# A change to a kernel

A Trainium2 kernel in raw Bass. Each change is traced through the code before it is run; then its result is given, and at the end why.

## The inputs

From the reference program:

~~~python
D_MODEL = 1024
BATCH = 1
SEQ = 256
DEPTH = 2
CHUNK = 64
Q_BLOCK = 128
EPS = 1e-6
NEG_INF = -1e30
GM_WIDTH = 512
GM_GROUPS = 4
GM_CH = GM_WIDTH // GM_GROUPS
GM_SPAN = 128
MLA_HEADS = 4
MLA_Q_RANK = 256
MLA_KV_RANK = 128
MLA_NOPE = 128
MLA_ROPE = 64
MLA_V = 128
ROPE_THETA = 10000.0
DIFF_HEADS = 4
DIFF_HEAD = 64
DIFF_V = 2 * DIFF_HEAD
REL_BUCKETS = 32
REL_MAX_DIST = 128
N_BRANCH = 3
BRANCH_WIDTH = 512
FFN_DENSE = 2816
N_EXPERTS = 8
TOP_K = 2
FFN_EXPERT = 3584
N_DENSE = (DEPTH + 1) // 2
N_MOE = DEPTH // 2
A_COLS = 2 * GM_WIDTH
C_Q_COLS = DIFF_HEADS * 2 * DIFF_HEAD
C_K_COLS = DIFF_HEADS * 2 * DIFF_HEAD
C_V_COLS = DIFF_HEADS * DIFF_V
IN_SIZES = (A_COLS, MLA_Q_RANK, MLA_KV_RANK, MLA_ROPE, C_Q_COLS, C_K_COLS, C_V_COLS)
IN_SPLITS = tuple(int(v) for v in np.cumsum(IN_SIZES)[:-1])
IN_WIDTH = int(sum(IN_SIZES))
kernel_name = 'hybrid_gmlp_mla_diffattn_moe_encoder'
~~~

The reference program's inputs, by name, type and shape:

~~~text
x: float32 [1, 256, 1024]
g_mix: float32 [2, 1024]
w_in: float32 [2, 1024, 3008]
gm_ln_g: float32 [2, 512]
gm_ln_b: float32 [2, 512]
gm_w_s: float32 [2, 4, 128, 128]
gm_b_s: float32 [2, 4, 128]
mla_g_cq: float32 [2, 256]
mla_g_ckv: float32 [2, 128]
mla_w_uq: float32 [2, 256, 768]
mla_w_ukv: float32 [2, 128, 1024]
diff_lq1: float32 [2, 64]
diff_lk1: float32 [2, 64]
diff_lq2: float32 [2, 64]
diff_lk2: float32 [2, 64]
diff_g_sub: float32 [2, 128]
rel_bias: float32 [32, 4]
w_gate: float32 [2, 3, 1024, 1024]
b_gate: float32 [2, 3, 1024]
w_branch: float32 [2, 3, 512, 1024]
w_o: float32 [2, 1024, 1024]
g_ffn: float32 [2, 1024]
ffn_w1: float32 [1, 1024, 2816]
ffn_w3: float32 [1, 1024, 2816]
ffn_w2: float32 [1, 2816, 1024]
moe_router: float32 [1, 1024, 8]
moe_w1: float32 [1, 8, 1024, 3584]
moe_w3: float32 [1, 8, 1024, 3584]
moe_w2: float32 [1, 8, 3584, 1024]
g_final: float32 [1024]
~~~

## The kernel

This version passes the check below. Parts that the changes do not touch are left out, as marked.

~~~python
import math
from contextlib import ExitStack
import concourse.bass as bass
from concourse import mybir
F32 = mybir.dt.float32
F32R = mybir.dt.float32r
I32 = mybir.dt.int32
ALU = mybir.AluOpType
ACT = mybir.ActivationFunctionType
AX = mybir.AxisListType
P = 128
TOKENS, D, DEPTH = 256, 1024, 2
NB = TOKENS // P
KD = D // P
# ... lines 15 to 17 left out
HEADS = 4
GM = 512
QR, KVR, NOPE, ROPE, VD = 256, 128, 128, 64, 128
HD = 64
QC = NOPE + ROPE
CW = QR + KVR + ROPE
FD, FE, NE = 2816, 3584, 8
# ... lines 25 to 28 left out
COLS = 32
TILES = P // COLS
SLOT = P
# ... lines 32 to 35 left out
LIGHT, CAP = PLAN.count("L"), 64
# ... lines 37 to 57 left out
def pair_units(p):
    return pair_width(p) // 256
ORDER = [(p, m, q) for p, m in ((0, 0), (0, 1), (1, 0), (1, 1), (0, 2), (2, 0), (2, 1), (1, 2), (3, 0), (3, 1), (2, 2), (3, 2))
# ... lines 61 to 67 stand in the diff
def first_before(n):
    users = [m for m in range(n) if FIRST[m] == FIRST[n]]
    return users[-1] + 1 if users else 0
def early_after(n):
    ends = [last_unit(G_BRS[1]), group_units(G_GATES[5])[0], last_unit(G_GATES[5]), last_unit(G_GATES[5]),
            last_unit(G_BRS[2]), last_unit(G_BRS[3]), last_unit(G_BRS[4])]
    return (DEPTH - 1) * LAYER0_UNITS + ends[n] + RAW
def loads_before(s, n):
    k = n % RING
    if isinstance(s, int) and s == 0:
        return FIRST[:n].count(FIRST[n])
# ... lines 79 to 90 left out
RING, EHI, EHI_WORK = 14, 4, 3
HI_OF = [n % 4 if n < 36 else (n - 36) % 3 for n in range(UNITS)]
# ... lines 93 to 106 left out
G_ROUTE = R_FFN + KD
# ... lines 108 to 110 left out
T_LOW = T_IOTA + SLOT + 1
# ... lines 112 to 119 left out
MIX_UNITS = 34
G_DQ, G_DK, G_C, G_DV, G_V, G_U = range(6)
G_GATES = [6, 7, 8, 9, 10, 13]
G_BRS = [11, 12, 14, 15, 16, 17]
G_O = 18
# ... lines 125 to 132 stand in the diff
        return [MIX_UNITS - 4 + g - G_O, MIX_UNITS - 2 + g - G_O]
    first = sum(1 if i in G_BRS else 2 for i in range(g))
    return [first] if g in G_BRS else [first, first + 1]
def last_unit(g):
    return group_units(g)[-1]
MIX_USES = (
    [(f"D{i}", i % 4) for i in range(8)]
# ... lines 140 to 147 left out
USES = (
# ... lines 149 to 151 left out
def nth_use(key):
    at = [k for k, _ in USES].index(key)
    bank = USES[at][1]
    return bank, sum(b == bank for _, b in USES[:at + 1])
def lambda_init(layer):
    return 0.8 - 0.6 * math.exp(-0.3 * layer)
def encoder(nc, ins, out):
    ctx = ExitStack()
    with ctx:
        arena_bytes = 211456
        base = -(-nc.sbuf_base // 512) * 512 + 1024
        ctx.enter_context(nc.sbuf_tensor("arena", [P, arena_bytes // 4], F32))
        def at(name, offset, shape, dtype=F32):
            size = 4
            for n in shape[1:]:
                size *= n
            assert offset + size <= arena_bytes, name
            return nc.alloc_sbuf_tensor_at(name, shape, dtype, offset=base + offset)
        place = [0]
        def keep(name, shape, dtype=F32):
            size = 4
            for n in shape[1:]:
                size *= n
            t = at(name, place[0], shape, dtype)
            place[0] += -(-size // 32) * 32
            return t
        X = keep("X", [P, NB, D])
# ... lines 179 to 186 stand in the diff
        mmask = keep("mmask", [P, SCORE])
        tab = keep("tab", [P, T_W])
        pcol = keep("pcol", [P, ROWS])
        gsub = keep("gsub", [P, DEPTH])
# ... lines 191 to 202 left out
        place[0] = -(-place[0] // 512) * 512
# ... lines 204 to 207 left out
        raw = [w(f"raw{i}", 8192 * i, [P, 4, 512]) for i in range(RAW)]
        wlo = [w(f"wlo{i}", 8192 * i, [P, 4, 512], F32R) for i in range(RAW)]
        whi = [w(f"whi{i}", 8192 * (RAW + i), [P, 4, 512], F32R) for i in range(HI)]
# ... lines 211 to 262 left out
        rsb = xn[:, 0, 0:TOKENS]
# ... lines 264 to 266 left out
        fsil = w("fsil", o, [P, 4, TOKENS])
        fh = w("fh", o + 4096, [P, 4, TOKENS])
        fhi = [w(f"fhi{i}", o + 8192 + 8192 * i, [P, 4, TOKENS], F32R) for i in range(2)]
        flo = [w(f"flo{i}", o + 12288 + 8192 * i, [P, 4, TOKENS], F32R) for i in range(2)]
# ... lines 271 to 277 stand in the diff
        elo = [w(f"elo{i}", a, [P, 2048], F32R) for i, a in enumerate(at_unit)]
        o += 8192 * (RING - 4)
        extra = {f"E{i}": w(f"extra{i}", 8192 * i, [P, 2048]) for i in range(EHI_WORK)}
        extra["E3"] = at("extra3", over_h, [P, 2048])
        extra["H"] = w("extra4", o, [P, 2048])
        hehi = w("hehi", o, [P, KD, SLOT], F32R)
        helo = w("helo", o + 4096, [P, KD, SLOT], F32R)
        gfin = w("gfin", o, [P, D])
# ... lines 286 to 307 left out
        place[0] = work + o
# ... lines 309 to 339 left out
        place[0] = -(-place[0] // 512) * 512
        ealo = keep("ealo", [P, 8, SLOT], F32R)
        he32 = keep("he32", [P, KD, CAP])
        big = [ctx.enter_context(nc.psum_tensor(f"big{i}", [P, 2, 512], F32)) for i in range(2)]
        small = ctx.enter_context(nc.psum_tensor("small", [P, 4, 512], F32))
        def sem(name):
            return ctx.enter_context(nc.semaphore(name))
# ... lines 347 to 359 left out
        raw_in = [sem(f"raw_in{i}") for i in range(RAW)]
        first_in = sem("first_in")
        first_hi = sem("first_hi")
        hi_ready = sem("hi_ready")
        lo_ready = sem("lo_ready")
        unit_done = sem("unit_done")
        filled = [sem(f"filled{i}") for i in range(4)]
        freed = [sem(f"freed{i}") for i in range(4)]
# ... lines 368 to 379 left out
        norm_lo = sem("norm_lo")
        first_block = sem("first_block")
# ... lines 382 to 407 left out
        gate_sum = sem("gate_sum")
        gate_done = [sem(f"gate_done{i}") for i in range(2)]
        br_read = [sem(f"br_read{i}") for i in range(2)]
# ... lines 411 to 416 stand in the diff
        fhi_ready = sem("fhi_ready")
        flo_ready = sem("flo_ready")
        router_in = sem("router_in")
# ... lines 420 to 428 left out
        extra_in = {n: sem(f"extra_in{n}") for n in EXTRAS if FIRST[n] in ("H", "E3")}
# ... lines 430 to 469 left out
        skew = nc.dram_tensor("skew", [P, HEADS * (2 * TOKENS - 1)], F32, kind="Internal")
# ... lines 471 to 474 left out
        def mixer_unit(l, u):
            g = next(g for g in range(MIX_GROUPS) if u in group_units(g))
            j = group_units(g).index(u)
            if g < 6:
                c0 = (DQ0, DK0, C0, DV0, V0, U0)[g]
                cols = CW if g == G_C else 512
                src = w_in[l, 512 * j:512 * j + 512, c0:c0 + cols]
            elif g in G_GATES:
                n, half = divmod(G_GATES.index(g), 2)
                src = w_gate[l, n, 512 * j:512 * j + 512, 512 * half:512 * half + 512]
            elif g in G_BRS:
                n, half = divmod(G_BRS.index(g), 2)
                src = w_branch[l, n, :, 512 * half:512 * half + 512]
            else:
# ... lines 489 to 510 stand in the diff
        def unit_in(engine, s, n):
            if isinstance(s, int) and s == 0 and n in extra_in:
                engine.wait_ge(extra_in[n], 16)
            elif isinstance(s, int) and s == 0 and n in EXTRAS:
                i = int(FIRST[n][1])
                engine.wait_ge(raw_in[i], 16 * (len(range(i, NU, RAW)) + 1))
            else:
                k = FIRST[n] if isinstance(s, int) and s == 0 else n % RING
# ... lines 519 to 523 left out
        def load_first(engine, n):
            src = ins["experts"][0, n, :, :]
# ... lines 526 to 529 left out
            engine.dma_start(raw_unit(0, n)[:, :], src).then_inc(done, 16)
# ... lines 531 to 541 left out
        def turn_tiles(t):
            p, half = divmod(t, 2)
            part = slice(4 * half, 4 * half + 4)
            hi, lo = hidden_tiles(p)
            return hi[:, part, :], lo[:, part, :]
# ... lines 547 to 553 stand in the diff
            return ap.unsqueeze(axis).to_broadcast(shape)
        block = ctx.enter_context(nc.Block())
        @block.sync
        def _(sp):
            for b in range(NB):
                sp.dma_start(X[:, b, :], ins["x"][0, b * P:(b + 1) * P, :]).then_inc(x_in[b], 16)
            for u in range(NU):
                src, kt, cols = units[u]
                if u == 3:
                    sp.dma_start(tab[:, P:T_W], ins["table"][:, P:T_W]).then_inc(tab_in, 16)
                if u >= RAW:
                    sp.wait_ge(unit_done, u - RAW + 1)
                if u == 0:
# ... lines 567 to 573 stand in the diff
                    if n == 2:
                        sp.wait_ge(br_read[0], 3 * (DEPTH - 1) + 1)
                    elif n == 6:
                        sp.wait_ge(br_read[1], 3 * (DEPTH - 1) + 2)
                    load_first(sp, n)
            for n in range(FIRST_EARLY, UNITS):
                if n == 7:
                    sp.wait_ge(unit_done, group_end(DEPTH - 1, G_BRS[5]))
                elif n == 8:
                    sp.wait_ge(br_read[1], 3 * DEPTH)
                elif n == 9:
                    sp.wait_ge(merged_ready, 4 * DEPTH)
                    sp.wait_ge(freed[3], nth_use((DEPTH - 1, "MT3"))[1])
                elif n == 11:
                    sp.wait_ge(unit_done, NU - 2)
                elif n == 14:
                    sp.wait_ge(unit_done, NU - 1)
                elif n == 16:
                    sp.wait_ge(unit_done, NU)
                elif n == 18:
                    sp.wait_ge(route_pe, 1)
                elif n > 18:
                    sp.wait_ge(eunit_done, first_before(n))
                load_first(sp, n)
            def load_expert(s, e):
                for n in range(UNITS):
                    sp.wait_ge(eunit_done, UNITS * s + (n - RING + 1))
                    src = ins["experts"][bass.ds(e, 1), n, :, :].rearrange("e p n -> p (e n)")
# ... lines 602 to 615 left out
        def _(pool):
            pool.dma_start(rb[:, :], ins["rel_bias"]).then_inc(rel_in, 16)
            pool.dma_start(onehot[:, :], ins["onehot"]).then_inc(rel_in, 16)
            def gate_bias(l):
                bank, n = nth_use((l, "CT1"))
                for i in range(6):
# ... lines 622 to 627 left out
                    part = slice(512 * (i % 2), 512 * (i % 2) + 512)
# ... lines 629 to 640 left out
            for i, name in enumerate(("diff_lq1", "diff_lk1", "diff_lq2", "diff_lk2")):
                src = ins[name].rearrange("(a l) d -> a (l d)", a=1).to_broadcast([P, DEPTH * HD])
# ... lines 643 to 693 left out
        def flat2(ap):
            return ap.rearrange("p a n -> p (a n)")
        @block.scalar
        def _(act):
            split = [0]
            def split_to(n):
                while split[0] <= min(n, NU - 1):
                    u = split[0]
                    _, kt, cols = units[u]
                    act.wait_ge(raw_in[u % RAW], 16 * (u // RAW + 1))
                    if u >= HI:
                        act.wait_ge(unit_done, u - HI + 1)
                    act.activation(whi[u % HI][:, 0:kt, 0:cols], raw[u % RAW][:, 0:kt, 0:cols],
                                   ACT.Copy).then_inc(hi_ready, 1)
                    split[0] += 1
            def turned_hi(n, gain, half):
                for k in range(4 * half, 4 * half + 4):
                    act.wait_ge(norm_turned, 4 * n + k // 2 + 1)
                    act.activation(hhi[:, k, :], norm_place(n, k), ACT.Copy,
                                   scale=pcol[:, gain + k:gain + k + 1]).then_inc(norm_hi, 1)
            def squares_of(n):
                for half in range(2):
                    for b in range(NB if n else 1):
                        if n:
                            act.wait_ge(x_ready, 4 * n - 4 + 2 * half + b + 1)
                        part = slice(512 * half, 512 * half + 512)
# ... lines 720 to 722 left out
            def deviation(n):
                act.wait_ge(var_ready, n + 1)
                act.activation(nsd[:, n, :], nvar[:, n, :], ACT.Sqrt, scale=1.0 / D, bias=eps[:, :]).then_inc(sd_ready, 1)
            def norm(n, gain, u):
                if n == 0:
# ... lines 728 to 733 left out
                    act.activation(whi[0][:, 0:2, :], raw[0][:, 0:2, :], ACT.Copy).then_inc(first_hi, 1)
                    deviation(n)
                    act.wait_ge(raw_in[0], 16)
                    act.activation(whi[0][:, 2:4, :], raw[0][:, 2:4, :], ACT.Copy).then_inc(hi_ready, 1)
# ... lines 738 to 746 left out
            def copy_small(l, use, dst, cols=512):
                bank, n = nth_use((l, use))
                act.wait_ge(filled[bank], n)
                act.activation(dst, small[:, bank, 0:cols], ACT.Copy).then_inc(freed[bank], 1)
            def round_small(l, use, dst, ready, scale=1.0):
# ... lines 752 to 757 stand in the diff
                act.wait_ge(gate_sum, 6 * l + i + 1)
                act.activation(part, part, ACT.Tanh, scale=0.5).then_inc(gate_done[G_GATES[i] % 2], 1)
            def mixer(l):
                u0 = l * LAYER0_UNITS
                norm(2 * l, R_MIX + KD * l, u0)
                split_to(u0 + 4)
                act.wait_ge(unit_done, group_end(l, G_DQ))
                act.activation(flat2(qdT[:, :, :]), flat2(big[0][:, :, :]), ACT.Copy).then_inc(qd_ready, 1)
                split_to(u0 + 8)
                act.wait_ge(unit_done, group_end(l, G_C))
# ... lines 768 to 778 left out
                act.wait_ge(unit_done, group_end(l, G_V))
# ... lines 780 to 836 left out
                for j in range(2):
                    bank, n = nth_use((l, f"AV{j}"))
                    act.wait_ge(freed[bank], n)
# ... lines 840 to 850 left out
                round_small(l, "PV1", flat2(bhi[1][:, 2:4, :]), bh_ready[1])
# ... lines 852 to 854 left out
                round_small(l, "DT0", flat2(bhi[2][:, 0:2, :]), bh_ready[2], gsub[:, l:l + 1])
                round_small(l, "DT1", flat2(bhi[2][:, 2:4, :]), bh_ready[2], gsub[:, l:l + 1])
                gate(l, 5)
# ... lines 858 to 876 stand in the diff
            act.wait_ge(eps_ready, 1)
            mixer(0)
            dense()
            mixer(1)
            def unit_hi(s, n):
# ... lines 882 to 890 left out
                if n == 0:
                    act.activation(ehi[0][:, 0:1024], eraw[0][:, 0:1024], ACT.Copy).then_inc(ehi_begun, 1)
                    act.activation(ehi[0][:, 1024:2048], eraw[0][:, 1024:2048], ACT.Copy).then_inc(ehi_ready, 1)
                    return
                act.activation(ehi[HI_OF[n]][:, :], eraw[n % RING][:, :], ACT.Copy).then_inc(ehi_ready, 1)
# ... lines 896 to 916 left out
            def turned(s, t):
                act.wait_ge(hid_turned, HE * wides_before(s) + t + 1)
                hi, _ = turn_tiles(t)
# ... lines 920 to 1025 left out
        def _(dve):
            steps = [0]
            def own(ins):
                steps[0] += 1
                ins.then_inc(dve_step, 1)
                dve.wait_ge(dve_step, steps[0])
            split = [0]
            def split_to(n):
                while split[0] <= min(n, NU - 1):
                    u = split[0]
                    _, kt, cols = units[u]
                    dve.wait_ge(hi_ready, u + 1)
                    dve.tensor_tensor(wlo[u % RAW][:, 0:kt, 0:cols], raw[u % RAW][:, 0:kt, 0:cols],
                                      whi[u % HI][:, 0:kt, 0:cols].bitcast(F32), ALU.subtract).then_inc(lo_ready, 1)
                    split[0] += 1
# ... lines 1041 to 1056 left out
            def norm(n, gain, u):
                if n == 0:
                    dve.wait_ge(x_in[1], 16)
                    for half in range(2):
                        part = slice(512 * half, 512 * half + 512)
# ... lines 1062 to 1077 left out
            def wait_filled(l, use):
                bank, n = nth_use((l, use))
                dve.wait_ge(filled[bank], n)
                return bank
            def rest_small(l, use, dst, hi, hi_sem, hi_count, scale=1.0):
                bank = wait_filled(l, use)
# ... lines 1084 to 1089 stand in the diff
                dve.tensor_tensor(t1, x1, cos, ALU.mult)
                own(dve.tensor_tensor(t2, x2, sin, ALU.mult))
                own(dve.tensor_tensor(out1, t1, t2, ALU.subtract))
# ... lines 1093 to 1098 left out
            def diff_scores(l, j):
                for i in range(4 * j, 4 * j + 4):
                    bank = wait_filled(l, f"D{i}")
# ... lines 1102 to 1104 left out
                    d.then_inc(freed[bank], 1)
                dve.wait_ge(freed[3], nth_use((l, f"D{4 * j + 3}"))[1])
# ... lines 1107 to 1109 left out
            def unit_lo(s, n):
                dve.wait_ge(ehi_ready, UNITS * wides_before(s) + n + 1)
                dve.tensor_tensor(elo[n % RING][:, :], eraw[n % RING][:, :],
                                  ehi[HI_OF[n]][:, :].bitcast(F32), ALU.subtract).then_inc(elo_ready, 1)
# ... lines 1114 to 1121 left out
            def mixer(l):
                u0 = l * LAYER0_UNITS
                norm(2 * l, R_MIX + KD * l, u0)
                if l == 0:
# ... lines 1126 to 1133 left out
                    for i in range(DEPTH):
                        for j in range(2):
                            part = slice(HD * i, HD * i + HD)
# ... lines 1137 to 1258 left out
                def values(j):
                    bank = wait_filled(l, f"AV{j}")
                    dve.tensor_copy(od[:, 2 * j:2 * j + 2, :, :].rearrange("p h b n -> p (h b n)"),
                                    small[:, bank, :]).then_inc(freed[bank], 1)
                def branch(i):
# ... lines 1264 to 1266 left out
                    dve.wait_ge(unit_done, group_end(l, g))
# ... lines 1268 to 1271 left out
                    part = slice(512 * half, 512 * half + 512)
                    dst = merged[:, :, part] if n == 0 else term[:, :, :]
                    if i > 2:
                        dve.wait_ge(merged_ready, 4 * l + i - 2)
                    dve.scalar_tensor_tensor(dst, gates[n][:, :, part], 1.0, big[pr][:, :, :],
                                             ALU.add, ALU.mult).then_inc(br_read[pr], 1)
                    if n:
                        dve.wait_ge(br_read[pr], 3 * l + reads)
                        dve.tensor_tensor(merged[:, :, part], merged[:, :, part], term[:, :, :],
                                          ALU.add).then_inc(merged_ready, 1)
# ... lines 1282 to 1289 stand in the diff
                branch(0)
                values(1)
                dve.wait_ge(odss, l + 1)
# ... lines 1293 to 1296 left out
                dve.tensor_tensor(o3, o3, bc(st[:, 7, :], 2, [P, NB * HEADS, P]), ALU.mult).then_inc(odn_ready, 1)
                rest_small(l, "PV0", flat2(blo[1][:, 0:2, :]), flat2(bhi[1][:, 0:2, :]), bh_ready[1], 2 * l + 1)
# ... lines 1299 to 1314 left out
                split_to(u0 + MIX_UNITS)
                if l:
                    dve.memset(ones[:, :], 1.0)
                    dve.memset(qE[:, :, :, EXTRA:EXTRA + 1], 0.0)
                    dve.memset(cur[:, :], float(LOOP + 1))
                    dve.memset(meta[:, 0:1], 0.0)
                    dve.memset(room[:, 0:1], float(CAP))
# ... lines 1322 to 1328 stand in the diff
                    dve.tensor_tensor(part, part, big[g % 2][:, b, :], ALU.add).then_inc(x_ready, 1)
                def tokens_taken(b, ks):
                    dve.wait_ge(norm_turned, 12 + 2 * b + 2)
                    for k in ks:
                        dve.tensor_scalar(hT[:, k, P * b:P * b + P], turned_place(b, k), pcol[:, G_ROUTE + k:G_ROUTE + k + 1],
                                          None, ALU.mult).then_inc(xt_dve, 1)
                if l == 0:
                    for i, g in enumerate((G_O, G_O + 1)):
# ... lines 1337 to 1340 left out
                else:
                    add(0, G_O)
                    add(0, G_O + 1)
                    add(1, G_O)
                    tokens_taken(0, range(4, KD))
                    add(1, G_O + 1)
                    tokens_taken(1, (4, 6))
            def dense():
                norm(1, R_FFN, MIX_UNITS)
# ... lines 1350 to 1377 stand in the diff
                        part = X[:, b, 512 * half:512 * half + 512]
                        dve.scalar_tensor_tensor(part, small[:, 2 * b + half, :], nrs[:, 1, b:b + 1], part,
                                                 ALU.mult, ALU.add).then_inc(x_ready, 1)
# ... lines 1381 to 1391 left out
            dve.tensor_copy(lgT[:, :], big[0][:, 0, 0:TOKENS]).then_inc(route_dve, 1)
            dve.wait_ge(route_pe, 2)
            own(dve.tensor_copy(lg[:, :, :], small[:, 1, 0:NB * NE].rearrange("p (b e) -> p b e", b=NB)))
            low = bc(tab[:, T_LOW:T_LOW + NE * NE].rearrange("p (e f) -> p e f", e=NE), 1, [P, NB, NE, NE])
# ... lines 1396 to 1647 left out
        def _(pe):
            ident = tab[:, T_ID:T_ID + P]
            def with_high(o, sh, sl, mh, start, **kw):
                pe.matmul(o, sh, mh, start=start, stop=False, **kw)
                return pe.matmul(o, sl, mh, start=False, stop=False, **kw)
            def with_low(o, sh, ml, stop, **kw):
                return pe.matmul(o, sh, ml, start=False, stop=stop, **kw)
            def token_unit(u, outs, ahi, alo, k0, first, last, tell=False, between=None, late=None):
                _, kt, cols = units[u]
                def high(b):
                    for k in range(kt):
                        with_high(outs[b][:, 0:cols], ahi[:, k0 + k, b * P:b * P + P], alo[:, k0 + k, b * P:b * P + P],
                                  whi[u % HI][:, k, 0:cols], first and k == 0)
                def low(b):
                    for k in range(kt):
                        i = with_low(outs[b][:, 0:cols], ahi[:, k0 + k, b * P:b * P + P], wlo[u % RAW][:, k, 0:cols],
                                     last and k == kt - 1)
                    return i
                pe.wait_ge(hi_ready, u + 1)
                high(0)
                if tell:
                    if between is not None:
                        between()
                    pe.wait_ge(lo_ready, u + 1)
                    low(0).then_inc(first_block, 1)
                    high(1)
                    if late is not None:
                        late()
                else:
                    high(1)
                    if between is not None:
                        between()
                    pe.wait_ge(lo_ready, u + 1)
                    low(0)
                i = low(1)
                i.then_inc(unit_done, 1)
            def feature_unit(u, pr, ahi, alo, k0, first, last, lows=None, between=None):
                _, kt, cols = units[u]
                def place(n):
                    return big[pr][:, n // 2, 256 * (n % 2):256 * (n % 2) + 256]
                for part in ((0, 2), (2, kt)) if u == 0 else ((0, kt),):
                    if part[1] < kt:
                        pe.wait_ge(first_hi, 1)
                    else:
                        pe.wait_ge(hi_ready, u + 1)
                    for n in range(cols // P):
                        for k in range(*part):
                            if lows is not None and n == 0:
                                pe.wait_ge(norm_lo, lows + k + 1)
                            w_of = whi[u % HI][:, k, n * P:n * P + P]
                            start = first and k == 0 and n % 2 == 0
                            pe.matmul(place(n), w_of, ahi[:, k0 + k, :], start=start, stop=False, skip_group_check=True)
                            pe.matmul(place(n), w_of, alo[:, k0 + k, :], start=False, stop=False, skip_group_check=True)
                if between is not None:
                    between()
                pe.wait_ge(lo_ready, u + 1)
                for n in range(cols // P):
                    for k in range(kt):
                        i = pe.matmul(place(n), wlo[u % RAW][:, k, n * P:n * P + P], ahi[:, k0 + k, :], start=False,
                                      stop=last and k == kt - 1, skip_group_check=True)
                i.then_inc(unit_done, 1)
# ... lines 1709 to 1737 left out
            def half_turned(n, half):
                for b in range(NB):
                    pe.wait_ge(x_ready, 4 * n - 4 + 2 * half + b + 1)
                    for k in range(4 * half, 4 * half + 4):
                        i = turn(norm_place(n, k)[:, P * b:P * b + P], X[:, b, k * P:k * P + P])
                        if b and k % 2:
                            i.then_inc(norm_turned, 1)
            def scale_turned(n):
                pe.wait_ge(rs_ready, n + 1)
                for b in range(NB):
                    i = turn(small[:, 3, P * b:P * b + P], nrs[:, n, b:b + 1].to_broadcast([P, P]))
                i.then_inc(rsb_made, 1)
# ... lines 1750 to 1803 left out
            def mixer(l):
# ... lines 1805 to 1941 left out
                for j in range(2):
                    for g in (G_O, G_O + 1):
                        if not j:
                            pe.wait_ge(br_read[g % 2], 3 * l + 3)
                        if not j and g == G_O + 1:
                            merged_turned(1)
                        wait_out(l, f"MT{2 * j}", f"MT{2 * j + 1}")
                        between, late = None, None
                        if j and g == G_O + 1:
                            between = (lambda: first_features(0)) if l else (lambda: half_turned(1, 0))
                            late = rest_turned if l else None
# ... lines 1953 to 1977 stand in the diff
            pe.wait_ge(ident_in, 16)
            mixer(0)
            dense()
            mixer(1)
            pe.wait_ge(router_in, 16)
            logits(0, range(KD))
            logits(1, range(4))
            tokens_turned(1, (range(4, KD),))
            logits(1, range(4, KD)).then_inc(route_pe, 1)
# ... lines 1987 to 2000 left out
            def spread(s, b, final):
# ... lines 2002 to 2009 left out
                for half in range(2):
                    rows, cols = slice(0, SLOT), slice(512 * half, 512 * half + 512)
                    if is_light(s):
                        rows, cols = slice(CAP * half, CAP * half + CAP), slice(0, 512)
# ... lines 2014 to 2058 left out
            def between(s, n, final=False):
                if n in SPREAD and not (isinstance(s, int) and s == 0):
                    spread(s - 1, SPREAD.index(n), final)
                if n == GATHERED and not final:
                    gather(s + 1, CAP if is_light(s + 1) else SLOT)
# ... lines 2064 to 2084 left out
                    def high(half, k):
                        t = tiles * q + k
                        cols = slice(512 * half, 512 * half + 512)
                        return with_high(out[0:SLOT, half, :], xhi[:, t, :], xlo[:, t, :], hi[:, k, cols], t == first_t)
                    def low(half, k):
                        t = tiles * q + k
                        cols = slice(512 * half, 512 * half + 512)
                        return with_low(out[0:SLOT, half, :], xhi[:, t, :], lo[:, k, cols], t == last_t)
# ... lines 2093 to 2221 left out
COLUMNS = ("g_mix", "g_ffn", "mla_g_cq", "mla_g_ckv", "diff_g_sub", "gm_b_s")
# ... lines 2223 to 2245 left out
    rows = np.concatenate([np.reshape(inputs[name], (-1, P)) for name in COLUMNS])
# ... lines 2247 to 2258 left out
~~~

## The check

Each version is built for the chip and then run in the instruction-level simulator with its race detector on. The run must end, and the outputs must be finite and agree with the reference within bounds. A version can fail by a data race, a semaphore race, a deadlock, NaN or inf, wrong values, a read of memory that it has not written, or a refusal by the build. The simulator fills memory that was never written with NaN and refuses most reads of bytes that still belong to an earlier tile.

## Change 1, to the kernel above

~~~diff
--- before.py
+++ after.py
@@ -61,7 +61,7 @@
          for q in range(pair_units(p))]
 UNITS = len(ORDER)
 assert UNITS == 42 and pair_width(PAIRS - 1) == 512
-FIRST = [4, 5, 6, 7, "H", 8, 9, 10, 11, 12, 13, "E0", "E1", 0, 1, "E2", 2, 3, "E3",
+FIRST = [4, 5, 6, 7, "H", 8, 9, 10, 11, 12, 13, "E1", "E2", 0, 1, 2, 3, "E0", "E3",
          4, 5, 6, 7, 8, 9, 10, 11, 12] + list(range(14))
 assert len(FIRST) == UNITS
 FIRST_EARLY, EXTRAS = 7, [n for n, k in enumerate(FIRST) if isinstance(k, str)]
@@ -125,8 +125,10 @@
 MIX_GROUPS = 20
 BR_READS = [(1, 1), (0, 1), (0, 2), (1, 2), (0, 3), (1, 3)]
 RAW, HI = 4, 3
-FSTEPS = -(-FD // 512)
-FFN_UNITS = 6 * FSTEPS
+FW = 256
+FSTEPS = FD // FW
+assert FSTEPS * FW == FD
+FFN_UNITS = 3 * FSTEPS
 LAYER0_UNITS = MIX_UNITS + FFN_UNITS
 def group_units(g):
     if g >= G_O:
@@ -179,8 +181,8 @@
         over_xn = place[0]
         xn = keep("xn", [P, NB, D])
         over_h = place[0]
-        hhi = keep("hhi", [P, KD, TOKENS], F32R)
-        hlo = keep("hlo", [P, KD, TOKENS], F32R)
+        hboth = keep("hboth", [P, KD, 2, TOKENS], F32R)
+        hhi, hlo = hboth[:, :, 0, :], hboth[:, :, 1, :]
         hT = at("hT", over_h, [P, KD, TOKENS])
         over_mask = place[0]
         bmask = keep("bmask", [P, HEADS, SCORE])
@@ -271,7 +273,7 @@
         ehi = [w(f"ehi{i}", 8192 * i, [P, 2048], F32R) for i in range(EHI_WORK)]
         ehi.append(at("ehi3", over_h, [P, 2048], F32R))
         o = 8192 * (RAW + HI)
-        at_unit = [8192 * (EHI_WORK + i) for i in (3, 1, 0, 2)]
+        at_unit = [8192 * (EHI_WORK + i) for i in (3, 0, 1, 2)]
         at_unit += [o + 8192 * i for i in (3, 6, 0, 7, 4, 1, 5, 2, 8, 9)]
         assert len(at_unit) == RING and at_unit[0] + 8192 == o
         eraw = [w(f"eraw{i}", a, [P, 2048]) for i, a in enumerate(at_unit)]
@@ -411,6 +413,7 @@
         merged_ready = sem("merged_ready")
         mhi_ready = sem("mhi_ready")
         rsb_made = sem("rsb_made")
+        part_copied = sem("part_copied")
         fz_ready = sem("fz_ready")
         fsil_ready = sem("fsil_ready")
         fh_ready = sem("fh_ready")
@@ -489,22 +492,21 @@
                 half = g - G_O
                 src = w_o[l, 512 * j:512 * j + 512, 512 * half:512 * half + 512]
             return src.rearrange("(k p) n -> p k n", p=P)
-        def ffn_width(f):
-            return min(512, FD - 512 * f)
         def ffn_unit(f, m):
-            wd = ffn_width(f)
-            if m < 4:
-                src = ins["ffn_w1" if m < 2 else "ffn_w3"]
-                src = src[0, 512 * (m % 2):512 * (m % 2) + 512, 512 * f:512 * f + wd]
+            if m < 2:
+                src = ins["ffn_w3" if m else "ffn_w1"][0, :, FW * f:FW * f + FW]
             else:
-                src = ins["ffn_w2"][0, 512 * f:512 * f + wd, 512 * (m - 4):512 * (m - 4) + 512]
+                src = ins["ffn_w2"][0, FW * f:FW * f + FW, :]
             return src.rearrange("(k p) n -> p k n", p=P)
+        def dense_view(t, m):
+            flat = t[:, :, :].rearrange("p a n -> p (a n)")
+            return flat.rearrange("p (k n) -> p k n", n=FW if m < 2 else D)
         units = [(mixer_unit(0, u), 4, CW if u in (4, 5) else 512) for u in range(MIX_UNITS)]
         for f in range(FSTEPS + 1):
             if f < FSTEPS:
-                units += [(ffn_unit(f, m), 4, ffn_width(f)) for m in range(4)]
+                units += [(ffn_unit(f, m), 4, 512) for m in range(2)]
             if f:
-                units += [(ffn_unit(f - 1, m), ffn_width(f - 1) // P, 512) for m in (4, 5)]
+                units += [(ffn_unit(f - 1, 2), 4, 512)]
         assert len(units) == LAYER0_UNITS
         units += [(mixer_unit(1, u), 4, CW if u in (4, 5) else 512) for u in range(MIX_UNITS)]
         NU = len(units)
@@ -547,7 +549,15 @@
         def turn_bank(t):
             return 3 if t % 2 or t == HE - 1 else 2
         def ffn_base(f):
-            return MIX_UNITS + (6 * f - 2 if f else 0)
+            return MIX_UNITS + (3 * f - 1 if f else 0)
+        def dense_part(u):
+            for f in range(FSTEPS + 1):
+                for m in range(2 if f < FSTEPS else 0):
+                    if u == ffn_base(f) + m:
+                        return m
+                if f and u == ffn_base(f) + (2 if f < FSTEPS else 0):
+                    return 2
+            return None
         def group_end(l, g):
             return l * LAYER0_UNITS + last_unit(g) + 1
         def bc(ap, axis, shape):
@@ -567,7 +577,9 @@
                     sp.dma_start(raw[0][:, 0:2, :], src[:, 0:2, :]).then_inc(first_in, 16)
                     sp.dma_start(raw[0][:, 2:4, :], src[:, 2:4, :]).then_inc(raw_in[0], 16)
                     continue
-                sp.dma_start(raw[u % RAW][:, 0:kt, 0:cols], src).then_inc(raw_in[u % RAW], 16)
+                part = dense_part(u)
+                place = raw[u % RAW][:, 0:kt, 0:cols] if part is None else dense_view(raw[u % RAW], part)
+                sp.dma_start(place, src).then_inc(raw_in[u % RAW], 16)
                 for n in range(FIRST_EARLY):
                     if early_after(n) != u:
                         continue
@@ -752,6 +764,10 @@
                 bank, n = nth_use((l, use))
                 act.wait_ge(filled[bank], n)
                 act.activation(dst, small[:, bank, :], ACT.Copy, scale=scale).then_inc(ready, 1)
+            def round_pair(l, use, dst, ready, scale):
+                bank, n = nth_use((l, use))
+                act.wait_ge(filled[bank], n)
+                act.activation(dst, small[:, bank, :].rearrange("p (a n) -> p a n", a=2), ACT.Copy, scale=scale).then_inc(ready, 1)
             def gate(l, i):
                 n, half = divmod(i, 2)
                 part = gates[n][:, :, 512 * half:512 * half + 512]
@@ -858,19 +874,24 @@
                 for half in range(2):
                     split_to(u0 + 31 + half)
                     for k in (2 * half, 2 * half + 1):
-                        round_small(l, f"MT{k}", flat2(hhi[:, 2 * k:2 * k + 2, :]), mhi_ready, 0.5)
+                        round_pair(l, f"MT{k}", hhi[:, 2 * k:2 * k + 2, :], mhi_ready, 0.5)
                 split_to(u0 + MIX_UNITS)
             def dense():
                 norm(1, R_FFN, MIX_UNITS)
                 for f in range(FSTEPS):
                     b = ffn_base(f)
-                    nt = ffn_width(f) // P
-                    split_to(b + 4)
+                    split_to(b + 2)
+                    act.wait_ge(unit_done, b + 1)
+                    act.activation(fsil[:, 0:2, :], big[0][:, :, 0:TOKENS], ACT.Copy).then_inc(part_copied, 1)
                     act.wait_ge(fz_ready, f + 1)
-                    act.activation(fsil[:, 0:nt, :], fsil[:, 0:nt, :], ACT.Silu).then_inc(fsil_ready, 1)
-                    split_to(b + 6)
+                    act.activation(fsil[:, 0:2, :], fsil[:, 0:2, :], ACT.Silu).then_inc(fsil_ready, 1)
+                    split_to(b + 3)
+                    act.wait_ge(unit_done, b + 2)
+                    if f:
+                        act.wait_ge(flo_ready, f)
+                    act.activation(fh[:, 0:2, :], big[1][:, :, 0:TOKENS], ACT.Copy).then_inc(part_copied, 1)
                     act.wait_ge(fh_ready, f + 1)
-                    act.activation(fhi[f % 2][:, 0:nt, :], fh[:, 0:nt, :], ACT.Copy).then_inc(fhi_ready, 1)
+                    act.activation(fhi[f % 2][:, 0:2, :], fh[:, 0:2, :], ACT.Copy).then_inc(fhi_ready, 1)
                 split_to(LAYER0_UNITS)
             act.dma_start(tab[:, T_ID:T_ID + P], ins["table"][:, T_ID:T_ID + P]).then_inc(ident_in, 16)
             act.dma_start(pcol[:, :], ins["columns"]).then_inc(cols_in, 16)
@@ -1084,6 +1105,11 @@
                 dve.wait_ge(hi_sem, hi_count)
                 dve.scalar_tensor_tensor(dst, small[:, bank, :], scale, hi.bitcast(F32), ALU.mult,
                                          ALU.subtract).then_inc(freed[bank], 1)
+            def rest_pair(l, use, dst, hi, hi_sem, hi_count, scale):
+                bank = wait_filled(l, use)
+                dve.wait_ge(hi_sem, hi_count)
+                dve.scalar_tensor_tensor(dst, small[:, bank, :].rearrange("p (a n) -> p a n", a=2), scale, hi.bitcast(F32),
+                                         ALU.mult, ALU.subtract).then_inc(freed[bank], 1)
             def negated_max(scores, dst, c, keys):
                 return dve.tensor_reduce(dst, scores[:, :, c:c + keys], AX.X, ALU.max, negate=True)
             def rope(x1, x2, cos, sin, t1, t2, out1, out2):
@@ -1282,8 +1308,8 @@
                 gate(l, 4)
                 def merged_rest(half):
                     for k in (2 * half, 2 * half + 1):
-                        rest_small(l, f"MT{k}", flat2(hlo[:, 2 * k:2 * k + 2, :]), flat2(hhi[:, 2 * k:2 * k + 2, :]),
-                                   mhi_ready, 4 * l + k + 1, 0.5)
+                        rest_pair(l, f"MT{k}", hlo[:, 2 * k:2 * k + 2, :], hhi[:, 2 * k:2 * k + 2, :],
+                                  mhi_ready, 4 * l + k + 1, 0.5)
                 split_to(u0 + 24)
                 values(0)
                 split_to(u0 + 25)
@@ -1322,7 +1348,7 @@
                     dve.memset(room[:, NE:NM], float(CAP + SLOT))
                 def add(b, g):
                     if b == 0:
-                        dve.wait_ge(first_block, 4 * l + g - G_O + 1)
+                        dve.wait_ge(first_block, 5 * l + g - G_O + 1)
                     else:
                         dve.wait_ge(unit_done, group_end(l, g))
                     part = X[:, b, 512 * (g - G_O):512 * (g - G_O) + 512]
@@ -1350,28 +1376,25 @@
                 scale_taken(1)
                 for f in range(FSTEPS):
                     b = ffn_base(f)
-                    nt = ffn_width(f) // P
-                    n = nt * TOKENS
+                    split_to(b + 2)
+                    dve.wait_ge(part_copied, 2 * f + 1)
+                    own(dve.tensor_tensor(fsil[:, 0:2, :], fsil[:, 0:2, :], big[0][:, :, TOKENS:2 * TOKENS], ALU.add))
+                    dve.tensor_tensor(fsil[:, 0:2, :], fsil[:, 0:2, :], bc(rsb, 1, [P, 2, TOKENS]), ALU.mult).then_inc(fz_ready, 1)
                     split_to(b + 3)
-                    dve.wait_ge(unit_done, b + 2)
-                    dve.tensor_tensor(fsil[:, 0:nt, :], flat2(big[0][:, :, :])[:, 0:n].rearrange("p (t n) -> p t n", t=nt),
-                                      bc(rsb, 1, [P, nt, TOKENS]), ALU.mult).then_inc(fz_ready, 1)
-                    split_to(b + 5)
-                    dve.wait_ge(unit_done, b + 4)
+                    dve.wait_ge(part_copied, 2 * f + 2)
+                    own(dve.tensor_tensor(fh[:, 0:2, :], fh[:, 0:2, :], big[1][:, :, TOKENS:2 * TOKENS], ALU.add))
                     dve.wait_ge(fsil_ready, f + 1)
-                    dve.tensor_tensor(flat2(fh[:, 0:nt, :]), flat2(fsil[:, 0:nt, :]), flat2(big[1][:, :, :])[:, 0:n],
-                                      ALU.mult).then_inc(fh_ready, 1)
-                    split_to(b + 6)
+                    dve.tensor_tensor(fh[:, 0:2, :], fh[:, 0:2, :], fsil[:, 0:2, :], ALU.mult).then_inc(fh_ready, 1)
                     dve.wait_ge(fhi_ready, f + 1)
-                    dve.tensor_tensor(flo[f % 2][:, 0:nt, :], fh[:, 0:nt, :], fhi[f % 2][:, 0:nt, :].bitcast(F32),
+                    dve.tensor_tensor(flo[f % 2][:, 0:2, :], fh[:, 0:2, :], fhi[f % 2][:, 0:2, :].bitcast(F32),
                                       ALU.subtract).then_inc(flo_ready, 1)
                 split_to(LAYER0_UNITS - 1)
                 for half in range(2):
                     for b in range(NB):
-                        if b == 0:
-                            dve.wait_ge(first_block, 2 + half + 1)
+                        if half and b:
+                            dve.wait_ge(unit_done, LAYER0_UNITS)
                         else:
-                            dve.wait_ge(unit_done, LAYER0_UNITS - 1 + half)
+                            dve.wait_ge(first_block, 2 + 2 * half + b + 1)
                         if half and b:
                             turned_lo(2, R_MIX + KD, 0)
                             split_to(LAYER0_UNITS)
@@ -1953,25 +1976,73 @@
                         token_unit(l * LAYER0_UNITS + group_units(g)[j], [big[g % 2][:, b, :] for b in range(NB)],
                                    hhi, hlo, 4 * j, j == 0, j == 1, tell=bool(j), between=between, late=late)
             def dense():
-                for f in range(FSTEPS + 1):
-                    if f < FSTEPS:
-                        b = ffn_base(f)
-                        for m in range(2):
-                            if f:
-                                pe.wait_ge((fz_ready, fh_ready)[m], f)
-                            first = f == 0 and m == 0
-                            for j in range(2):
-                                feature_unit(b + 2 * m + j, m, hhi, hlo, 4 * j, j == 0, j == 1, KD + 4 * j if first else None,
-                                             (lambda: half_turned(1, 1)) if first and j == 0 else None)
-                            if first:
-                                scale_turned(1)
-                    if f:
+                early, late = range(KD // 2), range(KD // 2, KD)
+                def high(u, m, ks, lows=None):
+                    pe.wait_ge(hi_ready, u + 1)
+                    weights = dense_view(whi[u % HI], m)
+                    for n in range(FW // P):
+                        for k in ks:
+                            if lows is not None and n == 0:
+                                pe.wait_ge(norm_lo, lows + k + 1)
+                            pe.matmul(big[m][:, n, :], weights[:, k, n * P:n * P + P],
+                                      hboth[:, k, :, :].rearrange("p h t -> p (h t)"), start=k == 0, stop=False, skip_group_check=True)
+                def low(u, m, ks):
+                    pe.wait_ge(lo_ready, u + 1)
+                    weights = dense_view(wlo[u % RAW], m)
+                    for n in range(FW // P):
+                        for k in ks:
+                            i = pe.matmul(big[m][:, n, 0:TOKENS], weights[:, k, n * P:n * P + P], hhi[:, k, :], start=False,
+                                          stop=k == KD - 1, skip_group_check=True)
+                    return i
+                def rows(u, f, half, b, between=None):
+                    out = small[:, 2 * b + half, :]
+                    cols, tokens = slice(512 * half, 512 * half + 512), slice(b * P, b * P + P)
+                    hi, lo = dense_view(whi[u % HI], 2), dense_view(wlo[u % RAW], 2)
+                    pe.wait_ge(hi_ready, u + 1)
+                    for k in range(FW // P):
+                        with_high(out, fhi[f % 2][:, k, tokens], flo[f % 2][:, k, tokens], hi[:, k, cols], f == 0 and k == 0)
+                    if between is not None:
+                        between()
+                    pe.wait_ge(lo_ready, u + 1)
+                    for k in range(FW // P):
+                        i = with_low(out, fhi[f % 2][:, k, tokens], lo[:, k, cols], f == FSTEPS - 1 and k == FW // P - 1)
+                    return i
+                u = ffn_base(0)
+                high(u, 0, early, KD)
+                half_turned(1, 1)
+                low(u, 0, early)
+                high(u + 1, 1, early)
+                low(u + 1, 1, early)
+                high(u, 0, late, KD)
+                low(u, 0, late).then_inc(unit_done, 1)
+                scale_turned(1)
+                high(u + 1, 1, late)
+                low(u + 1, 1, late).then_inc(unit_done, 1)
+                for f in range(1, FSTEPS):
+                    u = ffn_base(f)
+                    pe.wait_ge(fz_ready, f)
+                    high(u, 0, range(KD))
+                    low(u, 0, range(KD)).then_inc(unit_done, 1)
+                    pe.wait_ge(fh_ready, f)
+                    high(u + 1, 1, range(KD))
+                    low(u + 1, 1, range(KD)).then_inc(unit_done, 1)
+                    if f < FSTEPS - 1:
                         pe.wait_ge(flo_ready, f)
                         for half in range(2):
-                            u = (ffn_base(f) + 4 if f < FSTEPS else LAYER0_UNITS - 2) + half
-                            token_unit(u, [small[:, 2 * b2 + half, :] for b2 in range(NB)],
-                                       fhi[(f - 1) % 2], flo[(f - 1) % 2], 0, f == 1, f == FSTEPS, tell=f == FSTEPS,
-                                       between=(lambda: half_turned(2, 0)) if f == FSTEPS and half else None)
+                            for b in range(NB):
+                                i = rows(u + 2, f - 1, half, b)
+                        i.then_inc(unit_done, 1)
+                for half in range(2):
+                    for f in (FSTEPS - 2, FSTEPS - 1):
+                        u = LAYER0_UNITS - FSTEPS + f
+                        pe.wait_ge(flo_ready, f + 1)
+                        for b in range(NB):
+                            turns = half and b and f == FSTEPS - 2
+                            i = rows(u, f, half, b, (lambda: half_turned(2, 0)) if turns else None)
+                            if f == FSTEPS - 1 and not (half and b):
+                                i.then_inc(first_block, 1)
+                        if half:
+                            i.then_inc(unit_done, 1)
             pe.wait_ge(cold_ready, 1)
             for _ in range(3):
                 pe.matmul(small[:, 2, :], cold[:, 0:P], cold[:, :], start=True, stop=True)
~~~

### Trace

1. The diff in order.
 - `FIRST`: extras at n=11, 12, 17, 18 become E1, E2, E0, E3; slots 0 to 3 go to n=13 to 16.
 - Units: `FW`=256, `FSTEPS`=11, `FFN_UNITS`=33.
 - `hboth` interleaves hi and lo per k; `hhi`, `hlo` become views.
 - `at_unit` swaps the addresses of slots 1 and 2.
 - New semaphore `part_copied`.
 - `ffn_unit`, `dense_view`, `units`, `ffn_base`, `dense_part`, and the SP load through the view.
 - `round_pair`, `rest_pair` for MT0 to MT3.
 - ACT `dense`: copies out of `big[0]` and `big[1]`.
 - `first_block` base 4l becomes 5l.
 - DVE `dense`: half sums, new waits.
 - PE `dense`: `high`, `low`, `rows`, new order.

2. Unit numbering. f=0 gives 34, 35; f=1 gives 36, 37, 38; f=10 gives 63, 64, 65; the tail is 66. `34 + (3 * f - 1)` gives 36 and 63, and `LAYER0_UNITS` is 67. PE's tail formula `LAYER0_UNITS - FSTEPS + f` gives 65 for f=9 and 66 for f=10. `dense_part` returns 0, 1 or 2 for exactly these and None outside 34..66. The counts agree.

3. Shapes. A `[P,4,512]` tile flattened is 2048 wide: 8 by 256 for w1/w3 (1024 rows) and 2 by 1024 for w2 (256 rows). DMA shapes match, and the hi/lo split covers all 2048. In `high` the moving operand is 512 columns into `big[m][:, n, :]`, one bank, which the Trainium skill's PSUM page allows.

4. Do the halves sum correctly? Columns 0:256 receive Whi·hhi plus Wlo·hhi, and 256:512 receive Whi·hlo. Start occurs once per bank at k=0, early set; `low` and the late set use start=False. ACT copies the first half, then DVE adds the second. The second half never gets stop, but the calls carry `skip_group_check=True`, and `last_mm` changes nothing on the chip (PSUM page). Values agree.

5. Release order on units. PE incs: f=0 gives 35, 36; f=1 gives 37, 38, then `rows(38)` 39; f=10 gives 64, 65; the tail half 1 gives 66 at f=9 and 67 at f=10. Raw slots of 65 and 66 are 1 and 2; reloading them with 69 and 70 needs counts 66 and 67. Hi slots 2 and 0 are rewritten by 68 and 69 under the same counts. Both weights stay through both halves.

6. ACT against DVE, f=0: b=34. ACT `split_to(36)` needs unit_done 34, then waits 35, copies, and incs `part_copied` to 1. DVE waits 1, adds under `own`, multiplies, fz 1. PE's next write to `big[0]` waits fz 1. ACT `split_to(37)` needs 35, waits 36, and copies `big[1]`: `part_copied` 2. DVE waits 2, adds, waits fsil 1, multiplies: fh 1. PE's next `big[1]` write waits fh 1. The ACT and DVE reads of a bank are serial, so no collision.

7. Middle trip f=5, b=48. ACT overwrites `fsil` after having waited fh_ready 5, so DVE's read is over. It overwrites `fh` after flo_ready 5. `fhi[1]` was last read by rows of f=3, issued in PE iteration 4, ahead of unit 49, whose unit_done 50 ACT has waited. For f=10, `fhi[0]` belonged to f=8, read in iteration 9. No stale write.

8. Deadlock at the end? f=10: unit 65 needs unit_done 63, 66 needs 64, and 67 needs 65; PE reaches 65 before the tail. DVE `split_to(66)` precedes its adds, and its hi arrives from ACT's final split. PE waits flo 10 and 11. At half 1, f=9, b=1, `half_turned(2, 0)` waits x_ready 5 and 6; these need first_block 3 and 4, raised in half 0. The (1,0) add waits 5, and the last waits unit_done 67. No cycle.

9. `first_block` totals: mixer 2, dense 3, so layer 1 starts at 5 and waits 6, 7. This matches `5 * l`.

10. PE start: `low(u + 1, 1, early)` needs lo_ready 36 before `scale_turned(1)`. DVE's `scale_taken(1)` precedes `split_to(b + 2)`. The old order also ran unit 35's low before `scale_turned`, so the left-out DVE `norm` must already split unit 35. The norm_turned that it depends on from PE, through ACT, is raised by `half_turned(1, 1)` before unit 35 is touched. One difference: unit 34 now finishes only after the late k, so a left-out split of unit 37 ahead of the late turn would block. Nothing printed does that.

11. Does `high(u + 1, 1, early)` overwrite transposes still being taken? It now starts `big[1]` before norm_lo 16. `norm_place(1, k)` is in left-out lines. Eight pieces of 256 columns would fill the four `small` banks, and `scale_turned` uses `small` bank 3 only after norm_lo 16, which fits placement in `small`; the first half is also turned while `big[1]` is open. The late half's location is not decided by printed lines.

12. Layout of `hboth`: 8·2·1024 = 16384 bytes, as before. `hT` k 4 to 7 now covers bytes 4096 to 8191, that is `hboth` k 2 and 3, read only by the j=0 output units. `tokens_taken(0, range(4,KD))` follows `add(1, G_O)`, which waited for j=1 of that group; G_O+1's j=0 unit precedes the j=1 unit whose x result the DVE has added. That leaves no overlap with j=1 reads of k 4 to 7 (bytes 8192 up). `round_pair` and `rest_pair` write `[P,2,256]` views, legal for both engines.

13. Expert preloads: NU=101. Last users: raw1 is 97, raw2 98, raw3 99, raw0 100; whi2 98, whi0 99, whi1 100. n=11, 12, 13 go to raw1, raw2, whi2 after unit_done 99. n=14, 15 go to raw3, whi0 after 100. n=16, 17 go to whi1, raw0 after 101. The permutation and the `at_unit` swap fit the shifted modulus. `at_unit[0] + 8192 == o` still holds. The `raw_in` target in `unit_in` is computed from NU. How left-out step-0 code consumes the extras is not shown.

14. Weighing. All printed counts, slots and banks close. The riskiest new access is the early write of `big[1]` before the late transposes are taken; the printed line nearest to closing it is `small[:, 3, ...]` in `scale_turned`, after norm_lo 16. The forecast is a pass, with a data race there as the residual risk.

Verdict before the run: it passes the check (chance of passing: 77 in 100).

### Result

The version passed the check. It also gave the right result on a Trainium2 chip.

## Why change 1 passed

A near version read memory that it had not written, or went out of bounds:

~~~text
RuntimeError: Attempt to read data for sbuf tensor hboth_54 (id: 12) accessed memory that's potentially conflicting with
  - hhi_51 (line 171, 
~~~

From that version to this one (the hunks that bear on the fault; 4 others are left out):

~~~diff
--- before.py
+++ after.py
@@ -182,8 +182,7 @@
         xn = keep("xn", [P, NB, D])
         over_h = place[0]
-        hhi = keep("hhi", [P, KD, TOKENS], F32R)
-        hlo = keep("hlo", [P, KD, TOKENS], F32R)
+        hboth = keep("hboth", [P, KD, 2, TOKENS], F32R)
+        hhi, hlo = hboth[:, :, 0, :], hboth[:, :, 1, :]
         hT = at("hT", over_h, [P, KD, TOKENS])
-        hboth = at("hboth", over_h, [P, 2, KD, TOKENS], F32R)
         over_mask = place[0]
         bmask = keep("bmask", [P, HEADS, SCORE])
@@ -1977,6 +1985,6 @@
                             if lows is not None and n == 0:
                                 pe.wait_ge(norm_lo, lows + k + 1)
-                            pe.matmul(big[m][:, n, :].rearrange("p (h t) -> p h t", h=2), weights[:, k, n * P:n * P + P],
-                                      hboth[:, :, k, :], start=k == 0, stop=False, skip_group_check=True)
+                            pe.matmul(big[m][:, n, :], weights[:, k, n * P:n * P + P],
+                                      hboth[:, k, :, :].rearrange("p h t -> p (h t)"), start=k == 0, stop=False, skip_group_check=True)
                 def low(u, m, ks):
                     pe.wait_ge(lo_ready, u + 1)
~~~

The place most easily broken is the 512-column moving operand, which reads hi and lo under one name. The near version kept `hhi` and `hlo` as separate tensors and laid a third, `hboth = at("hboth", over_h, [P, 2, KD, TOKENS], F32R)`, over the same bytes. ACT and DVE wrote under the first two names, and PE read `hboth[:, :, k, :]`, under which nothing had been written. The message names that pair: a read of `hboth_54` conflicting with `hhi_51`. The rule, that bytes belong to the tensor they were written under, comes from the message and the stated check. The two layouts coincide byte for byte (8192 for each half), so the refusal concerns ownership; what a chip would do was not run.

Here `hboth = keep(...)` is the only allocation that holds hi and lo, and `hhi, hlo = hboth[:, :, 0, :], hboth[:, :, 1, :]` are views of it, so writes and reads share one owner. With KD before the half, hi and lo of one k are adjacent, and `"p h t -> p (h t)"` gives 512 contiguous columns. Two k's of one half are no longer contiguous, hence `round_pair` and `rest_pair`.

For the new PE order, `half_turned(1, 1)` waits `x_ready` 3 and 4, the adds out of `big[1]`, before `high(u + 1, 1, early)` writes there.

The trace in hindsight. One detail of step 8 is false: the hi of unit 66 does not come from ACT's final `split_to(LAYER0_UNITS)`. ACT's `split_to(b + 3)` in the trip f=10 (b=63) already splits unit 66, so the step's conclusion of no cycle stands. The other steps hold. The pass was reached by sound counts: steps 5, 8, 9 and 13 recount correctly (67 and 101 units, `first_block` 3, 4, 5, then 6, 7). The main risk was only grazed: step 12 checks the size of `hboth` and its overlap with `hT`, yet no step asks under which name the hi and lo bytes are written before PE reads them. Step 11 did not cite the `x_ready` 3 and 4 waits that protect the reads of `big[1]`. Steps 10, 11 and 13 rested partly on left-out lines: the DVE split of unit 35, `norm_place`, and the step-0 use of the extras. The simulator pass and the separate correct chip run show no failure from these doubts.

To carry over. When a change reads two existing buffers through one combined operand, check that the combined tensor is the single allocation and the old names are views of it, not a separate tensor placed at the same offset.
